# A change to a kernel

A Trainium2 kernel in raw Bass. Each change is traced through the code before it is run; then its result is given, and at the end why.

## The inputs

From the reference program:

~~~python
D_MODEL = 1024
BATCH = 1
SEQ = 128
DEPTH = 1
DEC_BATCH = 1
DEC_SEQ = 512
PAST_LEN = 128
GRID_W = 64
RMS_EPS = 1e-6
S5_WIDTH = D_MODEL // 2
S5_GROUP = 16
S5_GROUPS = S5_WIDTH // S5_GROUP
S5_STATE = 64
HG_HEADS = 4
HG_DK = 128
HG_DV = (D_MODEL // 2) // HG_HEADS
HG_WIDTH = HG_HEADS * HG_DV
HG_KW = HG_HEADS * HG_DK
HG_CHUNK = 64
N_EXPERTS = 16
N_GROUPS = 4
EXPERTS_PER_GROUP = N_EXPERTS // N_GROUPS
TOP_K = 2
D_FF = D_MODEL
MOE_BLOCK = 128
IN_COLS = S5_WIDTH + 3 * HG_KW + 2 * HG_WIDTH + 2 * D_MODEL
IN_SPLITS = (S5_WIDTH, S5_WIDTH + HG_KW, S5_WIDTH + 2 * HG_KW, S5_WIDTH + 3 * HG_KW,
             S5_WIDTH + 3 * HG_KW + HG_WIDTH, S5_WIDTH + 3 * HG_KW + 2 * HG_WIDTH,
             S5_WIDTH + 3 * HG_KW + 2 * HG_WIDTH + D_MODEL)
kernel_name = 'hybrid_s5_hgrn2_moe_diffusion_step'
~~~

The reference program's inputs, by name, type and shape:

~~~text
x_prompt: float32 [1, 128, 1024]
x_sample: float32 [1, 512, 1024]
state_s5_re: float32 [1, 1, 2, 32, 64]
state_s5_im: float32 [1, 1, 2, 32, 64]
state_hg: float32 [1, 1, 2, 4, 128, 128]
c: float32 [1, 1024]
c_ctx: float32 [1024]
w_ada: float32 [1, 1024, 6144]
b_ada: float32 [1, 6144]
norm1_w: float32 [1, 1024]
norm2_w: float32 [1, 1024]
w_in: float32 [1, 1024, 5120]
s5_lam_re: float32 [1, 2, 32, 64]
s5_lam_im: float32 [1, 2, 32, 64]
s5_log_step: float32 [1, 2, 32]
s5_b_re: float32 [1, 32, 64, 16]
s5_b_im: float32 [1, 32, 64, 16]
s5_c_re: float32 [1, 32, 16, 64]
s5_c_im: float32 [1, 32, 16, 64]
s5_d: float32 [1, 32, 16]
s5_w_glu: float32 [1, 512, 512]
s5_b_glu: float32 [1, 512]
hg_lb_logits: float32 [1, 2, 512]
hg_norm_w: float32 [1, 512]
w_br_s5: float32 [1, 512, 1024]
w_br_hg: float32 [1, 512, 1024]
w_out: float32 [1, 1024, 1024]
router_w: float32 [1024, 16]
router_b: float32 [16]
moe_w_gate: float32 [1, 16, 1024, 1024]
moe_w_up: float32 [1, 16, 1024, 1024]
moe_w_down: float32 [1, 16, 1024, 1024]
norm_f_w: float32 [1024]
~~~

## The kernel

This version passes the check below. Parts that the changes do not touch are left out, as marked.

~~~python
import itertools
import numpy as np
import concourse.bass as bass
from concourse import mybir
from contextlib import ExitStack
F32 = mybir.dt.float32
I32 = mybir.dt.int32
U8 = mybir.dt.uint8
ALU = mybir.AluOpType
ACT = mybir.ActivationFunctionType
AX = mybir.AxisListType
P = 128
D = 1024
KD = D // P
SAMPLE = 512
PROMPT = 128
TOK = SAMPLE + PROMPT
HALF = TOK // 2
CH = TOK // P
# ... lines 20 to 25 left out
GROUPS, STATE, GC = 32, 64, 16
# ... lines 27 to 32 left out
LEVELS = 7
SMALL_LEVELS = 5
# ... lines 35 to 40 stand in the diff
Y_ROWS = NBLK * MB
DFF = 1024
KF = DFF // P
STAGED = 10
# ... lines 45 to 61 left out
SMALL_COLS = _at
# ... lines 63 to 65 left out
def hybrid_step(nc, x_t, x_rows, pos_rows, small, const, masks, stream, w_out, norm_f, hg_state, router_w,
                w_gate, w_up, w_down, y_rows, s5_new, hg_new):
    ctx = ExitStack()
    with ctx:
        def sem(name):
            return ctx.enter_context(nc.semaphore(name))
        base = nc.sbuf_base
        base = (base + 63) // 64 * 64
        def at(name, offset, shape, dt=F32):
            return nc.alloc_sbuf_tensor_at(name, shape, dt, offset=base + offset)
        top = [0]
# ... lines 77 to 83 left out
        sm = put("small_params", [P, SMALL_COLS])
# ... lines 85 to 105 left out
        ring0 = top[0]
        ring = put("weight_ring", [P, RING, KD, P])
        qs0 = top[0]
# ... lines 109 to 123 left out
        end = top[0]
        top[0] = end + 2048
# ... lines 126 to 157 left out
        gates = at("gates", qs0 + 20480, [P, 2, 2, 2, HALF])
# ... lines 159 to 162 left out
        b2_row = at("shift2_row", pool0 + 8192, [P, 2, D])
        wo = at("w_out_sb", pool0 + 30720, [P, KD, D])
        xp = at("x_and_pos", pool0 + 63488, [P, 2, 2, D])
        x2 = at("x2", small_end, [P, CH, D])
        g2_row = at("gate2_row", ring0, [P, 2, D])
        nf_row = at("norm_f_row", ring0 + 8192, [P, D])
        g1_row = at("gate1_row", gone, [P, 2, D])
        h2 = at("h2", qs0 + 20480, [P, CH, D])
        h2_t = [at(f"h2_t{c}", ring0 + 12288 + 4096 * (c % 3), [P, KD, P]) for c in range(CH)]
# ... lines 172 to 178 stand in the diff
        ada_rows2 = [ada_rows, ada_rows_b]
        rt = at("router_tiles", gone, [P, 24, CH * EXPERTS])
        rcmp = at("router_compare", gone + 24 * 320, [P, 2, CH * EXPERTS * EPG])
        rint = at("router_ints", gone + 24 * 320 + 2560, [P, 80], I32)
        rw_scaled = at("router_w_scaled", end + 4096, [P, 2, KD, 32])
        rw_shift = at("router_w_shift", end + 6144, [P, KD, 2, EXPERTS])
        rbias = at("router_bias", end + 7168, [P, 2, EXPERTS])
        raw = at("router_raw", end + 7296, [P, CH, EXPERTS])
        part = at("router_parts", end + 7616, [P, 2, P])
        assert end + 7616 + 1024 <= top[0]
        rms2 = at("row_rms", gone + 24 * 320 + 2560 + 320, [P, 8 * CH])
# ... lines 190 to 208 stand in the diff
        def pair(job):
            n = job % 3
            return ps[:, 2 * n:2 * n + 2, 0:HALF]
        def pair_flat(job):
            n = job % 3
            return ps[:, 2 * n:2 * n + 2, :]
        def bank(job):
            return ps[:, 6 + job % 2, :]
        u_dram = nc.dram_tensor("u_scratch", [4, P, BLK, NB], F32, kind="Internal").ap()
        g_dram = nc.dram_tensor("g_scratch", [GROUPS, GC, BLK, NB], F32, kind="Internal").ap()
        x_sorted = nc.dram_tensor("x_sorted", [X_ROWS, D], F32, kind="Internal").ap()
        rows_dram = nc.dram_tensor("rows_dram", [64, P], F32, kind="Internal").ap()
        y_sorted = nc.dram_tensor("y_sorted", [Y_ROWS, D], F32, kind="Internal").ap()
# ... lines 222 to 235 left out
        gu_in = [sem(f"gu_in{s}") for s in range(KF)]
        dn_in = [sem(f"dn_in{s}") for s in range(KF)]
        stage_in = [sem(f"stage_in{s}") for s in range(STAGED)]
        stage_full = sem("stage_full")
        slot_free = sem("slot_free")
        slot_filled = sem("slot_filled")
        gate_free = sem("gate_free")
        route_ready = sem("route_ready")
        gu_done = sem("gu_done")
        down_done = sem("down_done")
# ... lines 246 to 264 left out
        rw_in = sem("rw_in")
        rw_ready = sem("rw_ready")
# ... lines 267 to 273 stand in the diff
        got_in = [sem(f"got_in{s}") for s in range(CH)]
# ... lines 275 to 281 stand in the diff
        y_last_ready = sem("y_last_ready")
# ... lines 283 to 303 left out
        xt_copied = sem("xt_copied")
        silu_ready = sem("silu_ready")
# ... lines 306 to 323 left out
        sel_ready = sem("sel_ready")
# ... lines 325 to 331 stand in the diff
        for name, count in (("ada1a", 2), ("ss1", 1), ("ada1b", 2), ("u", 4), ("v", 5), ("gt", 8), ("x", 8), ("ff", 4), ("fb_a", 2),
# ... lines 333 to 337 left out
        for name, count in (("ada1", 1), ("k", 4), ("att", 33), ("o", 5),
                            ("rows", 1), ("br", 32), ("wo", 16), ("prefix", 1)):
            V[name] = n
            n += count
        def par(name):
            a, m = SMALL[name]
            return sm[:, a:a + m]
# ... lines 345 to 347 left out
        def bc(ap, axis, m):
# ... lines 349 to 355 stand in the diff
        Y_ZERO = (EXPERTS - 2) * MB
        ZEROED = 16 * ((X_ROWS + P - 1) // P + (Y_ROWS - Y_ZERO + P - 1) // P - 2)
        H2_JOBS = "T0 L0 T1 L1 T2 L2 T3 L3 T4 L4".split()
        def h2_job(kind, c):
            return A["h2t"] + H2_JOBS.index(kind + str(c))
        MID_JOBS = ("Y0 B2 Y1 B3 Y2 Q0 Y3 Q1 Q2 Q3 E0 G0 G1 E1 G2 G3 E2 E3 O0 E4 O1 E5 O2 E6 "
                    "F0 F1 F2 F3 O3 R0 R1 R2 R3 E7").split()
        def mid_job(kind, n):
# ... lines 364 to 388 left out
        def _(sp):
            sp.dma_start(sm[:, :], small).then_inc(small_in, 16)
# ... lines 391 to 409 left out
            sp.wait_ge(tile_used, TILES)
            sp.dma_start(nf_row[:, :], norm_f[0:1, :].partition_broadcast(P)).then_inc(norm_f_in, 16)
            def first_expert(slots):
                for n in slots:
                    f, kind = n // 3, n % 3
                    sp.dma_start(w_slot[n][:, :, :], (w_gate, w_up, w_down)[kind][0, f, :, :, :])\
                        .then_inc(dn_in[f] if kind == 2 else gu_in[f], 16)
            sp.wait_ge(zeroed, ZEROED)
            sp.wait_ge(y_zeroed, 32)
            first_expert(range(0, 4))
            first_expert(range(17, 20))
# ... lines 421 to 431 left out
            def next_expert(n, staged):
                b = sp.value_load(rint[0:1, bass.ds(n + START, 1)], min_val=0, max_val=NBLK)
                e = sp.value_load(rint[0:1, bass.ds(n + EXPERT, 1)], min_val=0, max_val=EXPERTS - 1)
                for s in range(staged):
                    sp.wait_ge(slot_filled, n * STAGED + (s + 1 - STAGED))
                    load_staged(e, s)
                load_rest(b, e, staged)
            def load_staged(e, s):
                sp.dma_start(stage[s], (w_gate, w_up)[s % 2][bass.ds(e, 1), s // 2, :, :, :]
                             .rearrange("a p k c -> p (a k c)")).then_inc(stage_in[s], 16)
            def load_rest(b, e, staged):
                sp.wait_ge(gu_done, b * KF + (staged // 2 + 1))
                sp.sem_inc(gate_free, 1)
                for f in range(staged // 2, KF):
                    if f > staged // 2:
                        sp.wait_ge(gu_done, b * KF + (f + 1))
                    sp.dma_start(w_slot[3 * f][:, :, :], w_gate[bass.ds(e, 1), f, :, :, :]
                                 .rearrange("a p k c -> p (a k) c")).then_inc(gu_in[f], 16)
                    sp.dma_start(w_slot[3 * f + 1][:, :, :], w_up[bass.ds(e, 1), f, :, :, :]
                                 .rearrange("a p k c -> p (a k) c")).then_inc(gu_in[f], 16)
                if staged == 0:
                    for f in range(STAGED // 2):
                        sp.wait_ge(gu_in[f], 64)
                        sp.sem_inc(slot_filled, 2)
                for f in range(KF):
                    sp.wait_ge(down_done, b * KF + (f + 1))
                    sp.dma_start(w_slot[3 * f + 2][:, :, :], w_down[bass.ds(e, 1), f, :, :, :]
                                 .rearrange("a p k c -> p (a k) c")).then_inc(dn_in[f], 16)
            sp.wait_ge(act_took, h2_job("L", CH - 1) + 1)
            sp.wait_ge(route_ready, 1)
            first_b = sp.value_load(rint[0:1, START + 1:START + 2], min_val=0, max_val=NBLK)
            second = sp.value_load(rint[0:1, EXPERT + 1:EXPERT + 2], min_val=0, max_val=EXPERTS - 1)
# ... lines 464 to 472 stand in the diff
            with sp.Fori(2, EXPERTS - 1) as n:
                next_expert(n, STAGED)
# ... lines 475 to 490 left out
        def _(pool):
# ... lines 492 to 554 left out
            for c in range(CH):
                for j in range(2):
                    pool.indirect_dma_start(out=x_sorted, out_offset=bass.IndirectOffsetOnAxis(ap=dest(c, j), axis=0),
                                            in_=h2[:, c, :], in_offset=None).then_inc(x_scattered, 16)
            pool.sem_inc(y_copied, 1)
            pool.sem_inc(slot_filled, STAGED)
            pool.wait_ge(route_ready, 1)
            with pool.Fori(1, EXPERTS - 1) as n:
                b = pool.value_load(rint[0:1, bass.ds(n + START, 1)], min_val=0, max_val=NBLK)
                for s in range(STAGED):
                    f = s // 2
                    pool.wait_ge(stage_in[s], n * 16)
                    pool.sem_inc(stage_full, 1)
                    if s % 2 == 0:
                        pool.wait_ge(gu_done, b * KF + (f + 1))
                        pool.sem_inc(slot_free, 1)
                    nc.gpsimd.tensor_copy(w_slot[3 * f + s % 2][:, :, :].rearrange("p k c -> p (k c)"), stage[s])\
                        .then_inc(slot_filled, 1)
            stored = pool.value_load(rint[0:1, LAST2:LAST2 + 1], min_val=EXPERTS - 2, max_val=NBLK - 2)
            pool.wait_ge(y_stored, stored * 32 + 32)
            pool.sem_inc(blocks_done, 1)
            pool.wait_ge(blocks_done, 1)
            pool.wait_ge(slot_filled, (EXPERTS - 1) * STAGED)
            for c in range(CH):
                if c >= 2:
                    pool.wait_ge(got_used, c - 1)
                for j in range(2):
                    pool.indirect_dma_start(out=got[2 * (c % 2) + j], out_offset=None, in_=y_sorted,
# ... lines 583 to 585 left out
        def _(act):
# ... lines 587 to 609 left out
            nc.scalar.activation(rms[:, :, :], pair(A["ss1"]), ACT.Ln, scale=1.0 / D, bias=eps).then_inc(rms_log, 1)
# ... lines 611 to 623 left out
            def halves(ap):
# ... lines 625 to 639 left out
            for n in range(8):
# ... lines 641 to 648 left out
                nc.scalar.activation(xh[:, SB + 1:NB + 1, c0:c0 + 8].rearrange("p s (a i) -> p a i s", a=2), two,
                                     ACT.Copy).then_inc(act_took, 1)
# ... lines 651 to 792 left out
            take_logit(4)
# ... lines 794 to 850 stand in the diff
                nc.scalar.activation(fsq[:, :], fin[c][:, :], ACT.Square, accum_out=rms2[:, 16 + c:17 + c])\
                    .then_inc(fss_sum, 1)
                act.wait_ge(fss_sum, c + 1)
                nc.scalar.activation(rms2[:, 24 + c:25 + c], rms2[:, 16 + c:17 + c], ACT.Sqrt, scale=1.0 / D, bias=eps)\
                    .then_inc(fss_ready, 1)
        @block.vector
        def _(dve):
            steps = [0]
            vec = nc.vector
            def note(ins):
                steps[0] += 1
                ins.then_inc(dve_step, 1)
# ... lines 863 to 870 left out
            def pos_add():
                xs = x_tt[:, :, 0:SAMPLE].rearrange("p k (r c) -> p k r c", c=64)
                row = bc(par("pos_row").rearrange("p (k r) -> p k r", r=8), 3, 64)
# ... lines 874 to 878 left out
            def norm2(c):
# ... lines 880 to 887 left out
                vec.tensor_tensor(h2[:, c, :], h2[:, c, :], b2_row[:, cv, :], ALU.add).then_inc(h2_ready, 1)
# ... lines 889 to 1052 left out
            vec.nop().then_inc(scan_done, 1)
# ... lines 1054 to 1115 left out
            def take_tiles():
                for a, (c0, c1) in enumerate(TILE_CHUNKS):
# ... lines 1118 to 1120 left out
                    for j in range(4):
                        rows, to = slice(TILE * j, TILE * j + TILE), TILE * (j ^ 1)
# ... lines 1123 to 1125 left out
            def take_halves():
                for a, (c0, c1) in enumerate(HALF_CHUNKS):
# ... lines 1128 to 1130 left out
                    for j in range(2):
                        rows, to = slice(64 * j, 64 * j + 64), 64 * (1 - j)
# ... lines 1133 to 1187 left out
            vec.nop().then_inc(y_s5_ready, 1)
# ... lines 1189 to 1203 left out
            vec.nop().then_inc(dec_ready, 1)
            for j in range(4):
                rows = slice(TILE * j, TILE * j + TILE)
# ... lines 1207 to 1209 left out
            vec.nop().then_inc(att_ready, 1)
# ... lines 1211 to 1217 left out
            vec.nop().then_inc(states_ready, 1)
# ... lines 1219 to 1245 left out
            vec.nop().then_inc(row_out_ready, 1)
# ... lines 1247 to 1285 left out
            vec.nop().then_inc(raw_logit, 1)
# ... lines 1287 to 1339 left out
            cnt, ov, inc, ob, start, after = (rt[:, n, 0:16] for n in (N_CNT, N_OV, N_INC, N_OB, N_START, N_AFTER))
# ... lines 1341 to 1367 left out
            for j, n in enumerate((N_A, N_B)):
                done(vec.tensor_tensor(tile3(n), tile3(n), bc(rt[:, N_D5, 5 * j:5 * j + 5], 2, EXPERTS), ALU.is_equal))
# ... lines 1370 to 1375 stand in the diff
            done(vec.tensor_reduce(rt[:, N_T1, 0:NBLK], r1, AX.X, ALU.add))
            note(vec.tensor_copy(rint[:, 0:NBLK], rt[:, N_T1, 0:NBLK]))
            done(vec.tensor_tensor(sq2, bc(ids, 2, EXPERTS), bc(place, 1, EXPERTS), ALU.is_equal))
            done(vec.tensor_tensor(sq1, sq2, bc(start, 1, EXPERTS), ALU.mult))
            note(vec.tensor_reduce(turn, sq1, AX.X, ALU.add))
# ... lines 1381 to 1387 stand in the diff
            done(vec.tensor_scalar(rt[:, N_D5, 10:11], ob[:, 0:1], float(-MB), float(2 * MB), ALU.mult, ALU.add))
            vec.nop().then_inc(route_ready, 1)
            slots = bc(par("count")[:, 0:MB], 1, CH)
            hit1, hit2 = (rcmp[:, j, :].rearrange("p (c t) -> p c t", c=CH) for j in range(2))
            def last_places():
                done(vec.tensor_tensor(rt[:, N_A, 0:10], rt[:, N_D5, 0:10],
                                       rt[:, N_D5, 10:11].broadcast_to((P, 10)), ALU.add))
                note(vec.tensor_scalar(rt[:, N_A, 10:20], rt[:, N_A, 0:10], float(-MB), None, ALU.add))
            def last_hits(u):
                settle()
                note(vec.tensor_tensor(hit1, slots, bc(rt[:, N_A, 10 * u:10 * u + 5], 2, MB), ALU.is_equal))
                done(vec.tensor_tensor(hit2, slots, bc(rt[:, N_A, 10 * u + 5:10 * u + 10], 2, MB), ALU.is_equal))
                note(vec.tensor_tensor(hit1, hit1, bc(rt[:, N_GS, 20:25], 2, MB), ALU.mult))
                note(vec.tensor_tensor(hit2, hit2, bc(rt[:, N_GS, 25:30], 2, MB), ALU.mult))
            def last_pick(u):
                settle()
                note(vec.tensor_tensor(pick[:, u, :, 0, :], hit1, hit2, ALU.add))
                note(vec.tensor_tensor(pick[:, u, :, 1, :], hit1, hit2, ALU.add))
            last2 = dve.value_load(rint[0:1, LAST2:LAST2 + 1], min_val=EXPERTS - 2, max_val=NBLK - 2)
            def add_gathered(n):
# ... lines 1408 to 1410 left out
                row = got[2 * (c % 2) + j]
# ... lines 1412 to 1418 left out
                note(vec.tensor_tensor(x2[:, c, :], x2[:, c, :], row, ALU.add))
                if part == 3:
                    settle()
                    vec.nop().then_inc(got_used, 1)
            def take_last(u, cv):
                for half in range(2):
                    rows = slice(MB * half, MB * half + MB)
# ... lines 1426 to 1453 stand in the diff
                for _ in range(count):
                    add_gathered(added[0])
                    added[0] += 1
# ... lines 1457 to 1467 stand in the diff
                take_last(u, 1)
                dve.wait_ge(y_last_ready, 2 * u + 2)
                vec.nop().then_inc(y_copied, 1)
            for c in range(CH):
                dve.wait_ge(summed, c + 1)
                vec.tensor_tensor(fin[c][:, :].rearrange("p (a n) -> p a n", a=2), ps[:, 2 * (c % 2):2 * (c % 2) + 2, :],
# ... lines 1474 to 1478 left out
        def _(pe):
            mm = nc.tensor.matmul
# ... lines 1481 to 1520 left out
            def ada(job, t0, count):
                act_bank(job)
                for j in range(count):
                    w = tile(t0 + j)
                    for k in range(KD):
                        rows = slice(32 * (k % 4), 32 * (k % 4) + 32)
# ... lines 1527 to 1623 left out
            for n in range(4):
# ... lines 1625 to 1627 left out
                for jj in range(2):
                    j = 4 * (n // 2) + 2 * jj + g2
                    rows = slice(g2 * STATE, (g2 + 1) * STATE)
# ... lines 1631 to 1647 left out
            def s5_outputs(n):
# ... lines 1649 to 1656 left out
                for i in range(4):
                    pr = 4 * n + i
                    for ri in range(2):
                        for d in range(2):
                            col = d * 32 + ri * PAIRS + pr
                            for lo, hi in ((0, NB),) if d == 0 else ((0, SB), (SB, NB)):
                                for g2 in range(2):
                                    rows = slice(g2 * STATE, (g2 + 1) * STATE)
# ... lines 1665 to 1698 left out
            def select2(i):
# ... lines 1700 to 1702 left out
                nc.tensor.transpose(bank(job)[:, 0:P], ada_rows2[i % 2][:, 0:P], ident).then_inc(for_dve, 1)
            def out_gate(i, a):
                half_project(mid_job("O", i), T_G[i], a)
            def tile_products(name, keys, queries):
                for a, (c0, c1) in enumerate(TILE_CHUNKS):
                    job = att_job(name + str(a))
                    dve_bank(job)
                    for n, (c, h) in enumerate(itertools.product(range(c0, c1), range(HEADS))):
                        for j in range(4):
                            rows, cols = slice(TILE * j, TILE * j + TILE), slice(c * P + TILE * j, c * P + TILE * j + TILE)
# ... lines 1713 to 1723 left out
            def across(name, chunks, size):
                for a, (c0, c1) in enumerate(chunks):
                    job = att_job(name + str(a))
                    dve_bank(job)
                    for n, (c, h) in enumerate(itertools.product(range(c0, c1), range(HEADS))):
                        for j in range(P // size):
                            rows = slice(size * j, size * j + size)
# ... lines 1731 to 1774 left out
            tile_products("D", k_sum, q)
# ... lines 1776 to 1838 left out
            nc.tensor.transpose(bank(job)[0:64, 0:P], row_src[:, :], ident).then_inc(for_dve, 1)
# ... lines 1840 to 1859 left out
            pe.nop().then_inc(tile_used, owed[0])
# ... lines 1861 to 1918 left out
            mm(bank(job)[:, 0:80], con("before"), rt[:, 5, :], start=True, stop=True)
# ... lines 1920 to 2012 stand in the diff
                pe.wait_ge(y_last_ready, 2 * u + cv + 1)
                for half in range(2):
                    rows = slice(MB * half, MB * half + MB)
                    last = mm(ps[:, 2 * (c % 2) + half, :], pick_t[rows, u, c, :], y_last[rows, u, cv, :],
# ... lines 2017 to 2042 left out
        half = 1 << l
        masks[:, l] = (s // (2 * half) == t // (2 * half)) & (s // half != t // half)
    return cst, masks
def _positions():
# ... lines 2047 to 2051 left out
        return np.concatenate([np.sin(ang), np.cos(ang)], axis=-1).astype(np.float32)
    row, col = embed(SAMPLE // grid_w), embed(grid_w)
    full = np.concatenate([np.repeat(row, grid_w, axis=0), np.tile(col, (SAMPLE // grid_w, 1))], axis=-1)
    return row, col, full
def kernel(**inputs):
# ... lines 2057 to 2060 left out
    row, col, full = _positions()
# ... lines 2062 to 2068 left out
        at, n = SMALL[name]
# ... lines 2070 to 2094 left out
    fill("id16", np.tile(np.concatenate([np.eye(GC), np.zeros((GC, GC))]), (4, 1)))
    fill("count", np.arange(64)[None, :])
# ... lines 2097 to 2099 left out
    glu = glu.reshape(2, 2, P, 4, P).transpose(0, 2, 1, 3, 4).reshape(2, P, KD, P)
    br = np.concatenate([_tiles(a["w_br_s5"][0], KD), _tiles(a["w_br_hg"][0], KD)], axis=2)
    merge = np.stack([w_in[24:32], br, w_in[32:40]], axis=1).reshape(3 * KD, P, KD, P)
# ... lines 2103 to 2111 stand in the diff
        "pos_rows": full.reshape(SCH, P, D),
        "small": small,
        "const": cst,
        "masks": masks,
        "stream": stream,
        "w_out": a["w_out"][0].reshape(KD, P, D).transpose(1, 0, 2),
# ... lines 2118 to 2126 stand in the diff
    arrays, args = {}, []
    for name, x in ins.items():
        x = np.ascontiguousarray(x)
        arrays["in_" + name] = x
        args.append(nc.dram_tensor("in_" + name, x.shape, mybir.dt.from_np(x.dtype), kind="ExternalInput").ap())
    for name, shape in outs.items():
        args.append(nc.dram_tensor("out_" + name, shape, F32, kind="ExternalOutput").ap())
# ... lines 2134 to 2140 left out
~~~

## The check

Each version is built for the chip and then run in the instruction-level simulator with its race detector on. The run must end, and the outputs must be finite and agree with the reference within bounds. A version can fail by a data race, a semaphore race, a deadlock, NaN or inf, wrong values, a read of memory that it has not written, or a refusal by the build. The simulator fills memory that was never written with NaN and refuses most reads of bytes that still belong to an earlier tile. The race detector takes semaphore waits and drains, with what follows from them, as order. Queue order serves between TensorE's matmuls and transposes, except in the row-tile case below; on another engine it does not order a compute instruction's write after an earlier compute instruction's read, whatever the distance. It also counts as data races, when nothing orders them, two engines on one PSUM bank and 32-partition quadrant, reads included; two matmuls from different row tiles of one tiling mode into one bank and quadrant; and two Pool instructions in which different Q7 cores both read or both write the same 16 partitions, the cores being counted from each operand's start partition. A wait on an engine's compute instruction covers its earlier compute instructions. Most reads of SBUF or PSUM bytes last written under another tensor's name are refused, padding included.

## Change 1, to the kernel above

~~~diff
--- before.py
+++ after.py
@@ -35,6 +35,9 @@
 TILE = 32
 EXPERTS, EGROUPS, EPG = 16, 4, 4
 MB = 64
+SUB = MB // 2
+Q = 4
+QC = D // Q
 OVER = (2 * TOK - EXPERTS) // MB
 NBLK = EXPERTS + OVER
 X_ROWS = (NBLK + 2) * MB
@@ -172,7 +175,7 @@
         zero = at("zero", end, [P, 512])
         pick = at("last_tokens", ring0 + 17408, [P, 2, CH, 2, MB])
         pick0 = at("first_tokens", ring0 + 22528, [P, CH, MB])
-        pick_t = at("last_tokens_t", qs0, [P, 2, CH, P])
+        pick_t = at("last_tokens_t", end, [P, 2, CH, P])
         ada_rows = at("ada_rows", end, [P, GRP * P])
         assert base + end + 2048 <= nc.sbuf_usable_end
         ada_rows1 = [at(f"ada_rows1_{i}", pool0 + 2048 * i, [P, GRP * P]) for i in range(4)]
@@ -190,19 +193,20 @@
         rw = at("router_w_sb", gone + 24 * 320 + 2560 + 512, [P, KD, EXPERTS])
         assert gone + 24 * 320 + 2560 + 512 + 512 <= small_end
         w_slot = [at(f"expert_w{s}", end - s * 4096, [P, KD, P]) for s in range(3 * KF)]
-        x_blk = at("x_block", qs0, [P, 512])
-        x_blk_t = at("x_block_t", qs0 + 2048, [P, KD, MB])
-        act_t = at("act_t", qs0 + 4096, [P, KF, MB])
-        y_blk = at("y_block", qs0 + 6144, [P, 512])
-        silu = at("silu_tmp", qs0 + 8192, [P, 2, 256])
-        acts = at("activations", qs0 + 10240, [P, 2, 256])
+        w_pair = [at(f"expert_w_pair{k}", end - (3 * k + 1) * 4096, [P, 2, D]) for k in range(KF)]
+        x_blk = at("x_block", qs0, [P, 2, QC])
+        x_blk_t = at("x_block_t", qs0 + 2048, [P, 2, KD, SUB])
+        act_t = at("act_t", qs0 + 4096, [P, KF, 2, SUB])
+        y_blk = at("y_block", qs0 + 6144, [P, 2, QC])
+        silu = at("silu_tmp", qs0 + 8192, [P, 2, QC])
+        acts = at("activations", qs0 + 10240, [P, 2, QC])
         y_last = at("y_last", qs0 + 12288, [P, 2, 2, 512])
         got = [at(f"gathered{i}", qs0 + 20480 + i * 4096, [P, D])[:, :] for i in range(4)]
         b_at = SMALL["b_re"][0]
         y_last_rows = y_last[:, :, :, :].rearrange("p u v n -> p (u v n)")
-        stage = [at("staged0", end + 4096, [P, D])[:, :], sm[:, b_at:b_at + D], at("staged2", ring0 + 12288, [P, D])[:, :],
+        stage = [at("staged0", end + 5120, [P, D])[:, :], sm[:, b_at:b_at + D], at("staged2", ring0 + 12288, [P, D])[:, :],
                  y_last_rows[:, 0:D], y_last_rows[:, D:2 * D], at("staged5", qs0 + 36864, [P, D])[:, :]] + got
-        assert end + 8192 <= top[0] and len(stage) == STAGED and qs0 + 40960 <= end - 23 * 4096
+        assert end + 9216 <= top[0] and len(stage) == STAGED and qs0 + 40960 <= end - 23 * 4096
         fin = [at(f"final{i}", pool0 + (10 + i) * 4096, [P, D]) for i in range(CH)]
         fsq = at("final_sq", pool0 + 15 * 4096, [P, D])
         ps = ctx.enter_context(nc.psum_tensor("ps", [P, 8, 512], F32))
@@ -267,7 +271,6 @@
         raw_logit = sem("raw_logit")
         x_blk_in = sem("x_blk_in")
         y_copied = sem("y_copied")
-        xt_done = sem("xt_done")
         y_stored = sem("y_stored")
         y_zeroed = sem("y_zeroed")
         blocks_done = sem("blocks_done")
@@ -275,7 +278,6 @@
         pick_ready = sem("pick_ready")
         pick0_ready = sem("pick0_ready")
         picked0 = sem("picked0")
-        picked0_copied = sem("picked0_copied")
         pick_turned = sem("pick_turned")
         pick_taken = sem("pick_taken")
         got_used = sem("got_used")
@@ -325,7 +327,7 @@
         c_zeroed = sem("c_zeroed")
         xs_ready = sem("xs_ready")
         prod_ready = sem("prod_ready")
-        act_turned = sem("act_turned")
+        half_done = sem("half_done")
         act_ready = sem("act_ready")
         n = 0
         A = {}
@@ -349,7 +351,7 @@
             shape = list(ap.shape)
             return ap.unsqueeze(axis).broadcast_to(tuple(shape[:axis] + [m] + shape[axis:]))
         ident, ones = con("ident"), con("ones")
-        TOTAL, DEST = NBLK, NBLK + 1
+        DEST = NBLK
         START = DEST + 2 * CH
         EXPERT = START + EXPERTS
         LAST2 = EXPERT + EXPERTS
@@ -464,9 +466,10 @@
             for s in range(STAGED - 5):
                 load_staged(second, s)
             sp.wait_ge(x_scattered, 16 * 2 * CH)
-            sp.wait_ge(xt_done, 1)
-            for g in range(2):
-                sp.dma_start(x_blk[MB * g:MB * g + MB, :], x_sorted[MB:2 * MB, 512 * g:512 * g + 512]).then_inc(x_blk_in, 16)
+            for h in range(2):
+                sp.dma_start(x_blk[:, h, :], x_sorted[MB + SUB * h:MB + SUB * h + SUB, :].rearrange("t (q c) -> q t c", q=Q))\
+                    .then_inc(x_blk_in, 16)
+            sp.wait_ge(picked0, 1)
             for s in range(STAGED - 5, STAGED):
                 load_staged(second, s)
             load_rest(first_b, second, STAGED)
@@ -794,57 +797,41 @@
             nc.scalar.activation(rms2[:, 33:34], eps, ACT.Sigmoid)
             act.wait_ge(raw_logit, 1)
             nc.scalar.activation(rt[:, 0, :], raw[:, :, :].rearrange("p c e -> p (c e)"), ACT.Sigmoid).then_inc(logit_in, 1)
-            def copy_x():
-                nc.scalar.activation(x_blk_t[:, :, :].rearrange("p (g j) t -> p g j t", g=2),
-                                     ps[:, 6, :].rearrange("p (j g t) -> p g j t", j=4, g=2), ACT.Copy).then_inc(xt_copied, 1)
             act.wait_ge(zeroed, ZEROED)
             act.wait_ge(y_zeroed, 32)
             act.sem_inc(y_stored, 32)
-            act.wait_ge(picked0, 1)
-            nc.scalar.activation(x_blk[:, :], ps[:, 5, :], ACT.Copy).then_inc(picked0_copied, 1)
-            act.wait_ge(xt_done, 1)
-            copy_x()
-            def take_gates(a):
-                nc.scalar.activation(silu[:, a, :], ps[:, 2 * a, 0:256], ACT.Silu).then_inc(silu_ready, 1)
-            def copy_act(a):
-                nc.scalar.activation(act_t[:, 4 * a:4 * a + 4, :].rearrange("p f t -> p (f t)"), ps[:, 5 + 2 * a, 0:256],
-                                     ACT.Copy).then_inc(act_ready, 1)
+            def take_gates(h):
+                nc.scalar.activation(silu[:, h, :], ps[:, h, QC:2 * QC], ACT.Silu).then_inc(silu_ready, 1)
             def load_x(row):
-                for g in range(2):
-                    act.dma_start(x_blk[MB * g:MB * g + MB, :], x_sorted[bass.ds(row, MB), 512 * g:512 * g + 512])\
+                for h in range(2):
+                    act.dma_start(x_blk[:, h, :], x_sorted[bass.ds(row + SUB * h, SUB), :].rearrange("t (q c) -> q t c", q=Q))\
                         .then_inc(x_blk_in, 16)
             act.wait_ge(route_ready, 1)
             last2 = act.value_load(rint[0:1, LAST2:LAST2 + 1], min_val=EXPERTS - 2, max_val=NBLK - 2)
             with act.Fori(0, NBLK) as i:
                 with act.If(i < last2):
-                    for a in range(2):
-                        act.wait_ge(gu_done, i * KF + (4 * a + 4))
-                        take_gates(a)
-                        act.wait_ge(act_turned, i * 2 + (a + 1))
-                        copy_act(a)
-                    act.wait_ge(xt_done, i + 2)
-                    copy_x()
+                    act.wait_ge(half_done, i + 1)
+                    take_gates(0)
+                    act.wait_ge(gu_done, i * KF + KF)
+                    take_gates(1)
+                    act.wait_ge(xt_copied, i + 2)
                     load_x(i * MB + 2 * MB)
                     act.wait_ge(y_copied, i + 2)
-                    for half in range(2):
-                        act.dma_start(y_sorted[bass.ds(i * MB, MB), 512 * half:512 * half + 512],
-                                      y_blk[MB * half:MB * half + MB, :]).then_inc(y_stored, 16)
+                    for h in range(2):
+                        act.dma_start(y_sorted[bass.ds(i * MB + SUB * h, SUB), :].rearrange("t (q c) -> q t c", q=Q),
+                                      y_blk[:, h, :]).then_inc(y_stored, 16)
                 act.nop()
             for u in range(2):
-                for a in range(2):
-                    act.wait_ge(gu_done, last2 * KF + (u * KF + 4 * a + 4))
-                    take_gates(a)
-                    act.wait_ge(act_turned, last2 * 2 + (2 * u + a + 1))
-                    copy_act(a)
-                act.wait_ge(xt_done, last2 + (u + 2))
-                copy_x()
-                load_x(last2 * MB + (u + 2) * MB)
-            act.wait_ge(x_blk_in, last2 * 32 + 96)
-            act.wait_ge(pick_turned, 1)
-            turned = pick_t[:, :, :, :].rearrange("p u c t -> p (u c t)")
-            nc.scalar.activation(turned[:, 0:512], ps[:, 7, :], ACT.Copy)
-            nc.scalar.activation(turned[:, 512:1024], ps[:, 5, :], ACT.Copy)
-            nc.scalar.activation(turned[:, 1024:1280], ps[:, 6, 0:256], ACT.Copy).then_inc(pick_taken, 1)
+                act.wait_ge(half_done, last2 + (u + 1))
+                take_gates(0)
+                act.wait_ge(gu_done, last2 * KF + (u * KF + KF))
+                take_gates(1)
+                if u == 0:
+                    act.wait_ge(pick_turned, 1)
+                    turned = pick_t[:, :, :, :].rearrange("p u c t -> p (u c t)")
+                    nc.scalar.activation(turned[:, 0:512], ps[:, 7, :], ACT.Copy)
+                    nc.scalar.activation(turned[:, 512:1024], ps[:, 5, :], ACT.Copy)
+                    nc.scalar.activation(turned[:, 1024:1280], ps[:, 6, 0:256], ACT.Copy).then_inc(pick_taken, 1)
             nc.scalar.activation(rms2[:, 32:33], eps, ACT.Sqrt)
             for c in range(CH):
                 act.wait_ge(x3_ready, c + 1)
@@ -1370,6 +1357,8 @@
                 done(vec.tensor_tensor(rt[:, n, :], rt[:, n, :], rt[:, N_W, :], ALU.mult))
                 done(vec.tensor_reduce(rt[:, N_GS, 20 + 5 * j:25 + 5 * j], tile3(n), AX.X, ALU.add))
             vec.tensor_copy(rint[:, DEST:DEST + 2 * CH], rt[:, N_D5, 0:10]).then_inc(dest_ready, 1)
+            dve.wait_ge(picked0, 1)
+            vec.transpose(x_blk_t[:, :, :, :].rearrange("p h k t -> p (h k t)"), ps[:, 5, :]).then_inc(xt_copied, 1)
             own = bc(par("count")[:, 0:NBLK], 2, EXPERTS)
             r1 = rcmp[:, :, :].rearrange("p a n -> p (a n)")[:, 0:NBLK * EXPERTS].rearrange("p (j e) -> p j e", j=NBLK)
             done(vec.tensor_tensor(r1, own, bc(after, 1, NBLK), ALU.is_ge))
@@ -1381,7 +1370,6 @@
             done(vec.tensor_tensor(sq2, sq2, bc(ids, 1, EXPERTS), ALU.mult))
             done(vec.tensor_reduce(key, sq2, AX.X, ALU.add))
             done(vec.tensor_reduce(ob[:, 0:1], after, AX.X, ALU.max))
-            note(vec.tensor_copy(rint[:, TOTAL:TOTAL + 1], ob[:, 0:1]))
             note(vec.tensor_copy(rint[:, EXPERT:EXPERT + EXPERTS], key))
             done(vec.tensor_scalar(rint[:, START:START + EXPERTS], turn, -1.0, None, ALU.add))
             note(vec.tensor_scalar(rint[:, LAST2:LAST2 + 1], ob[:, 0:1], -2.0, None, ALU.add))
@@ -1426,28 +1414,41 @@
                     last = vec.tensor_tensor(y_last[rows, u, cv, :], ps[rows, 4, :],
                                              g2_row[rows, cv, 512 * half:512 * half + 512], ALU.mult)
                 last.then_inc(y_last_ready, 1)
-            def take_prod(a):
-                vec.tensor_tensor(acts[:, a, :], silu[:, a, :], ps[:, 2 * a + 1, 0:256], ALU.mult).then_inc(prod_ready, 1)
-            for a in range(2):
-                dve.wait_ge(silu_ready, a + 1)
-                take_prod(a)
-                if a == 0:
+            def take_prod(h):
+                vec.tensor_tensor(acts[:, h, :], silu[:, h, :], ps[:, h, 0:QC], ALU.mult).then_inc(prod_ready, 1)
+            def turn_act(h):
+                vec.transpose(act_t[:, :, h, :], acts[:, h, :].rearrange("p (j l) -> p j l", l=SUB)).then_inc(act_ready, 1)
+            def turn_x():
+                vec.transpose(x_blk_t[:, :, :, :].rearrange("p h k t -> p (h k t)"),
+                              x_blk[:, :, :].rearrange("p h c -> p (h c)")).then_inc(xt_copied, 1)
+            for h in range(2):
+                dve.wait_ge(silu_ready, h + 1)
+                take_prod(h)
+                dve.wait_ge(prod_ready, h + 1)
+                turn_act(h)
+                if h == 0:
                     last_places()
-                last_hits(a)
-                last_pick(a)
+                last_hits(h)
+                last_pick(h)
             settle()
             vec.nop().then_inc(pick_ready, 1)
+            dve.wait_ge(x_blk_in, 32)
+            turn_x()
             dve.wait_ge(down_done, KF)
             dve.wait_ge(y_stored, 32)
-            vec.tensor_copy(y_blk[:, :], ps[:, 4, :]).then_inc(y_copied, 1)
+            vec.tensor_copy(y_blk[:, :, :].rearrange("p h c -> p (h c)"), ps[:, 4, :]).then_inc(y_copied, 1)
             with dve.Fori(1, NBLK) as i:
                 with dve.If(i < last2):
-                    for a in range(2):
-                        dve.wait_ge(silu_ready, i * 2 + (a + 1))
-                        take_prod(a)
+                    for h in range(2):
+                        dve.wait_ge(silu_ready, i * 2 + (h + 1))
+                        take_prod(h)
+                        dve.wait_ge(prod_ready, i * 2 + (h + 1))
+                        turn_act(h)
+                    dve.wait_ge(x_blk_in, i * 32 + 32)
+                    turn_x()
                     dve.wait_ge(down_done, i * KF + KF)
                     dve.wait_ge(y_stored, i * 32 + 32)
-                    vec.tensor_copy(y_blk[:, :], ps[:, 4, :]).then_inc(y_copied, 1)
+                    vec.tensor_copy(y_blk[:, :, :].rearrange("p h c -> p (h c)"), ps[:, 4, :]).then_inc(y_copied, 1)
                 dve.nop()
             added = [0]
             def add_some(count):
@@ -1457,11 +1458,16 @@
             dve.wait_ge(gate2_in, 16)
             for u, (ahead, beside, behind) in enumerate(((0, 0, 6), (3, 6, 5))):
                 add_some(ahead)
-                dve.wait_ge(silu_ready, last2 * 2 + (2 * u + 1))
-                take_prod(0)
-                add_some(beside)
-                dve.wait_ge(silu_ready, last2 * 2 + (2 * u + 2))
-                take_prod(1)
+                for h in range(2):
+                    dve.wait_ge(silu_ready, last2 * 2 + (2 * u + h + 1))
+                    take_prod(h)
+                    dve.wait_ge(prod_ready, last2 * 2 + (2 * u + h + 1))
+                    turn_act(h)
+                    if h == 0:
+                        add_some(beside)
+                if u == 0:
+                    dve.wait_ge(x_blk_in, last2 * 32 + 32)
+                    turn_x()
                 add_some(behind)
                 dve.wait_ge(down_done, last2 * KF + (u * KF + KF))
                 take_last(u, 0)
@@ -1920,93 +1926,90 @@
             mm(bank(job)[:, 80:160], ones, rt[:, 5, :], start=True, stop=True).then_inc(for_dve, 1)
             pe.wait_ge(h2_ready, CH)
             pe.wait_ge(pick0_ready, 1)
-            def turn_x():
-                for j in range(4):
-                    last = nc.tensor.transpose(ps[:, 6, j * P:(j + 1) * P], x_blk[:, j * P:(j + 1) * P], ident)
-                last.then_inc(xt_done, 1)
-            def gates(s):
-                half, kp = s // 4, s % 4
-                for k2 in range(2):
-                    for w in range(2):
-                        rows = w_slot[3 * s + w][:, :, :].rearrange("p k c -> p (k c)")
-                        for g in range(2):
-                            at_col = 512 * k2 + 256 * g
-                            last = mm(ps[MB * g:MB * g + MB, 2 * half + w, 0:256], x_blk_t[:, 2 * kp + k2, :],
-                                      rows[:, at_col:at_col + 256], start=(kp == 0 and k2 == 0), stop=(kp == 3 and k2 == 1))
-                last.then_inc(gu_done, 1)
-            def turn_act(a):
-                for j in range(2):
-                    last = nc.tensor.transpose(ps[:, 5 + 2 * a, j * P:(j + 1) * P], acts[:, a, j * P:(j + 1) * P], ident)
-                last.then_inc(act_turned, 1)
-            def down(f):
+            def gates(h, k):
+                for g in range(Q):
+                    last = mm(ps[SUB * g:SUB * g + SUB, h, :].rearrange("p (w c) -> p w c", w=2), x_blk_t[:, h, k, :],
+                              w_pair[k][:, :, QC * g:QC * g + QC], start=(k == 0), stop=(k == KD - 1))
+                if h == 1:
+                    last.then_inc(gu_done, 1)
+                elif k == KD - 1:
+                    last.then_inc(half_done, 1)
+            def down(h, j):
+                for g in range(Q):
+                    last = mm(ps[SUB * g:SUB * g + SUB, 4, QC * h:QC * h + QC], act_t[:, j, h, :],
+                              w_slot[3 * j + 2][:, 2 * g:2 * g + 2, :].rearrange("p k c -> p (k c)"),
+                              start=(j == 0), stop=(j == KF - 1))
+                if h == 1:
+                    last.then_inc(down_done, 1)
+            def down_both(j):
                 for half in range(2):
-                    last = mm(ps[MB * half:MB * half + MB, 4, :], act_t[:, 4 * (f // 4) + 2 * (f % 2) + f // 2 % 2, :],
-                              w_slot[3 * f + 2][:, 4 * half:4 * half + 4, :].rearrange("p k c -> p (k c)"),
-                              start=(f == 0), stop=(f == KF - 1))
+                    last = mm(ps[MB * half:MB * half + MB, 4, :], act_t[:, j, :, :].rearrange("p h t -> p (h t)"),
+                              w_slot[3 * j + 2][:, 4 * half:4 * half + 4, :].rearrange("p k c -> p (k c)"),
+                              start=(j == 0), stop=(j == KF - 1))
                 last.then_inc(down_done, 1)
             pe.wait_ge(act_took, h2_job("L", CH - 1) + 1)
-            for c in range(CH):
-                for g in range(2):
-                    last = mm(ps[MB * g:MB * g + MB, 5, :], pick0[:, c, :], h2[:, c, 512 * g:512 * g + 512],
-                              start=(c == 0), stop=(c == CH - 1))
+            for h in range(2):
+                for c in range(CH):
+                    for q4 in range(Q):
+                        last = mm(ps[SUB * q4:SUB * q4 + SUB, 5, QC * h:QC * h + QC], pick0[:, c, SUB * h:SUB * h + SUB],
+                                  h2[:, c, QC * q4:QC * q4 + QC], start=(c == 0), stop=(c == CH - 1))
             last.then_inc(picked0, 1)
-            pe.wait_ge(picked0_copied, 1)
-            turn_x()
             pe.wait_ge(xt_copied, 1)
-            for s in range(KF):
-                pe.wait_ge(gu_in[s], 32)
-                gates(s)
-                if s == 4:
-                    pe.wait_ge(prod_ready, 1)
-                    turn_act(0)
-            for f in range(KF):
-                if f == 2:
-                    pe.wait_ge(prod_ready, 2)
-                    turn_act(1)
-                if f % 4 == 0:
-                    pe.wait_ge(act_ready, f // 4 + 1)
-                pe.wait_ge(dn_in[f], 16)
-                down(f)
-                if f == KF - 2:
-                    pe.wait_ge(x_blk_in, 32)
-                    turn_x()
+            for k in range(KD):
+                pe.wait_ge(gu_in[k], 32)
+                gates(0, k)
+            for k in range(KD):
+                gates(1, k)
+            for h in range(2):
+                pe.wait_ge(act_ready, h + 1)
+                for j in range(KF):
+                    if h == 0:
+                        pe.wait_ge(dn_in[j], 16)
+                    down(h, j)
             pe.wait_ge(route_ready, 1)
-            blocks = pe.value_load(rint[0:1, TOTAL:TOTAL + 1], min_val=EXPERTS, max_val=NBLK)
+            last2 = pe.value_load(rint[0:1, LAST2:LAST2 + 1], min_val=EXPERTS - 2, max_val=NBLK - 2)
+            def wait_gates(e, k):
+                if k < STAGED // 2:
+                    pe.wait_ge(slot_filled, e * STAGED + (2 * k + 2))
+                else:
+                    pe.wait_ge(gu_in[k], e * 32 + 32)
             with pe.Fori(1, NBLK) as i:
-                with pe.If(i < blocks):
+                with pe.If(i < last2):
                     e = pe.value_load(rint[0:1, bass.ds(i, 1)], min_val=0, max_val=EXPERTS - 1)
                     pe.wait_ge(xt_copied, i + 1)
-                    for s in range(KF):
-                        if s < STAGED // 2:
-                            pe.wait_ge(slot_filled, e * STAGED + (2 * s + 2))
-                        else:
-                            pe.wait_ge(gu_in[s], e * 32 + 32)
-                        gates(s)
-                        if s == 4:
-                            pe.wait_ge(prod_ready, i * 2 + 1)
-                            turn_act(0)
-                    for f in range(KF):
-                        if f == 2:
-                            pe.wait_ge(prod_ready, i * 2 + 2)
-                            turn_act(1)
-                        if f % 4 == 0:
-                            pe.wait_ge(act_ready, i * 2 + (f // 4 + 1))
-                        pe.wait_ge(dn_in[f], e * 16 + 16)
-                        if f == 0:
-                            pe.wait_ge(y_copied, i + 1)
-                        if f == KF // 2:
-                            pe.wait_ge(x_blk_in, i * 32 + 32)
-                        down(f)
-                        if f == KF // 2:
-                            turn_x()
+                    for k in range(KD):
+                        wait_gates(e, k)
+                        gates(0, k)
+                    for k in range(KD):
+                        gates(1, k)
+                    pe.wait_ge(act_ready, i * 2 + 1)
+                    pe.wait_ge(y_copied, i + 1)
+                    for j in range(KF):
+                        pe.wait_ge(dn_in[j], e * 16 + 16)
+                        down(0, j)
+                    pe.wait_ge(act_ready, i * 2 + 2)
+                    for j in range(KF):
+                        down(1, j)
                 pe.nop()
-            pe.wait_ge(pick_ready, 1)
-            pe.wait_ge(xt_copied, blocks + 1)
-            pe.nop()
-            for n in range(2 * CH):
-                last = nc.tensor.transpose(ps[:, (7, 5, 6)[n // 4], (n % 4) * P:(n % 4 + 1) * P],
-                                           pick[:, n // CH, n % CH, :, :].rearrange("p a t -> p (a t)"), ident)
-            last.then_inc(pick_turned, 1)
+            for u in range(2):
+                e = pe.value_load(rint[0:1, bass.ds(last2 + u, 1)], min_val=0, max_val=EXPERTS - 1)
+                pe.wait_ge(xt_copied, last2 + (u + 1))
+                for k in range(KD):
+                    wait_gates(e, k)
+                    gates(0, k)
+                for k in range(KD):
+                    gates(1, k)
+                if u == 0:
+                    pe.wait_ge(pick_ready, 1)
+                    for n in range(2 * CH):
+                        last = nc.tensor.transpose(ps[:, (7, 5, 6)[n // 4], (n % 4) * P:(n % 4 + 1) * P],
+                                                   pick[:, n // CH, n % CH, :, :].rearrange("p a t -> p (a t)"), ident)
+                    last.then_inc(pick_turned, 1)
+                pe.wait_ge(act_ready, last2 * 2 + (2 * u + 2))
+                pe.wait_ge(y_copied, last2 + (u + 1))
+                for j in range(KF):
+                    pe.wait_ge(dn_in[j], e * 16 + 16)
+                    down_both(j)
             pe.wait_ge(pick_taken, 1)
             def add_last(c, u):
                 cv = 0 if c < SCH else 1
@@ -2103,9 +2106,8 @@
     mid = [ada[16:20], glu[0:1], ada[20:24], glu[1:2], ada[24:32], w_in[20:21], ada[32:36], w_in[21:22], ada[36:40],
            w_in[22:23], ada[40:44], w_in[23:24], ada[44:48]]
     stream = np.concatenate([ada[0:16], w_in[0:4], w_in[16:20], w_in[8:16], w_in[4:8]] + mid + [merge], axis=0)
-    def expert_cols(w):
-        halves = w.reshape(EXPERTS, 4, 2, P, 2, 512).transpose(0, 4, 1, 3, 2, 5)
-        return np.ascontiguousarray(halves).reshape(EXPERTS, KF, P, KD, P)
+    def expert_rows(w):
+        return np.ascontiguousarray(w.reshape(EXPERTS, Q, KD, SUB, D).transpose(0, 2, 1, 3, 4)).reshape(EXPERTS, KF, P, KD, P)
     ins = {
         "x_t": x_all.T.reshape(KD, P, TOK).transpose(1, 0, 2),
         "x_rows": x_all.reshape(CH, P, D),
@@ -2118,9 +2120,9 @@
         "norm_f": a["norm_f_w"].reshape(1, D),
         "hg_state": a["state_hg"][0, 0],
         "router_w": a["router_w"].reshape(KD, P, EXPERTS).transpose(1, 0, 2),
-        "w_gate": expert_cols(a["moe_w_gate"][0]),
-        "w_up": expert_cols(a["moe_w_up"][0]),
-        "w_down": a["moe_w_down"][0].reshape(EXPERTS, KF, P, KD, P),
+        "w_gate": expert_rows(a["moe_w_gate"][0]),
+        "w_up": expert_rows(a["moe_w_up"][0]),
+        "w_down": expert_rows(a["moe_w_down"][0]),
     }
     outs = {"y_rows": (CH, P, D), "s5_new": (P, SLOT), "hg_new": (2, HEADS, P, P)}
     nc = bacc.Bacc("TRN2", target_bir_lowering=False, num_devices=1)
~~~

### Trace

1. The diff, hunk by hunk.
- Constants: `SUB`=32, `Q`=4, `QC`=256 appear.
- `pick_t` moves from `qs0` to `end`.
- New tensors `w_pair[k]` at `end - (3*k+1)*4096`, [P, 2, D]. `x_blk`, `x_blk_t`, `act_t` and `y_blk` are reshaped at the same offsets. `staged0` moves to `end + 5120`.
- Semaphores `xt_done`, `picked0_copied` and `act_turned` go; `half_done` comes. `TOTAL` goes, so `DEST` = NBLK.
- SP: `x_blk` loads lose the `xt_done` wait; `picked0` is waited before the last five staged loads.
- ACT: the PSUM copies of x and activations go; `take_gates(h)` reads bank h, and `load_x` and the y stores take the quartered layout.
- DVE: 32x32 transposes `turn_x` and `turn_act`, and a first transpose of bank 5.
- PE: gates over h and k in banks 0 and 1, down in bank 4, the last two blocks peeled out of the loop.
- Host: `expert_rows` for all three expert weights.

2. Is the quartered layout numerically consistent? `x_blk[:, h, :]` puts token 32h+t, column 256q+c on partition 32q+t. A 32x32 block transpose with c = 32k+l gives `x_blk_t[32q+l, h, k, t]`, feature 256q+32k+l. `expert_rows` reshapes the row index as (Q, KD, SUB) and transposes it to (KD, Q, SUB): slot k, partition 32q+l holds row 256q+32k+l. These agree. The gate output sits at partition 32g+t, column c, meaning FF index 256g+c; its transpose is `act_t[32g+l, j, h, t]`, matching slot j of `w_down`. The layout is sound.

3. Which half of the bank is the gate? `w_slot[3k+1]` (up) is at `end - (3k+1)*4096`, and `w_slot[3k]` (gate) is 4096 bytes above. `w_pair[k]` spans 8192 bytes per partition, so w=0 is up and w=1 is gate. `take_gates` reads columns 256:512 and `take_prod` reads 0:256. The selection matches.

4. Are the PSUM groups safe? In `gates`, each g writes quadrant g of bank h, 512 fp32, one full bank, with start at k=0. In `down`, h=0 finishes j=7 before h=1 starts in the same quadrants at columns 256:512. The Trainium skill's PSUM page says a first matmul clears bits and not data, so the finished columns 0:256 survive. The initial pick uses the same order in bank 5. No partial sum is lost.

5. Do PE writes collide with readers? Block i reads bank 0 through ACT after `half_done` i+1 while PE writes bank 1, a different bank. Bank 0 is rewritten only after PE waits on `act_ready` i*2+1, which follows `prod_ready` and the product. Bank 4 is guarded by `y_copied` i+1. Bank 5 was read by the DVE before `xt_copied` reached 1; the later pick transposes follow that wait. No conflict is found here.

6. Do the SBUF reuses hold? `acts[:, h, :]` is rewritten one block later: the old `turn_act` read raises `act_ready`, PE waits, then `half_done`, `silu_ready` and the DVE wait follow. `act_t` is rewritten after that same `half_done`, issued after the earlier down matmuls, and TensorE completes matmuls in order. `x_blk_t` is rewritten after `silu_ready` for h=1, hence after `gu_done` for all of `gates(1, k)`. Each reuse has a chain.

7. Do the counts meet? For the first block `xt_copied` is 1, and SP raises `x_blk_in` to 32; `turn_x` raises `xt_copied` to 2. ACT at i=0 waits for 2, loads row 128 and brings `x_blk_in` to 64; the DVE at i=1 waits 1*32+32=64. At last2 the DVE waits last2*32+32, which SP plus last2 loads supply. `gu_done` per block is 8, since only h=1 increments. `down_done` is 8 by `down(1, j)` or `down_both`. The PE loop covers i < last2, and u=0,1 cover last2 and last2+1. No count is short.

8. Can the new `dve.wait_ge(picked0, 1)` close a cycle? PE reaches `picked0` after `h2_ready` and `pick0_ready`. The printed DVE lines from `dest_ready` to the end of routing do not raise `pick0_ready`, so its source is in left-out lines and cannot be placed exactly. Nothing printed shows a cycle.

9. Who writes `w_pair`, under that name? The only appearances are its allocation and the read `w_pair[k][:, :, QC * g:QC * g + QC]` in `gates`. The writers are `sp.dma_start(w_slot[n][:, :, :], ...)` for the first expert, the same tensors in `load_rest`, and the Pool `nc.gpsimd.tensor_copy(w_slot[3 * f + s % 2]...)`. These go to `expert_w{s}`, separate tensors from `alloc_sbuf_tensor_at`. Could `w_pair` be a view of them? It is not: `at` allocates it under its own name `expert_w_pair{k}`, overlapping two others. For k=0 its bytes are `end-4096` to `end+4096`, last written as `expert_w1` and `expert_w0`. The check refuses most reads of bytes last written under another tensor's name. The old code read `w_slot[3 * s + w]` under the writing name.

10. When is it met? PE waits `gu_in[0]` at 32, so both loads have landed under `expert_w0` and `expert_w1`; then `gates(0, 0)` reads `expert_w_pair0`. This is the first expert matmul, on every schedule. Nothing writes the pair name before it.

11. Is there another name problem? `pick_t` is written by ACT and read by PE as `last_tokens_t`; 5120 bytes from `end` finish where `staged0` begins, but they cover `expert_w0`'s neighbourhood only from `end` up. `expert_w0` itself runs from `end` to `end+4096`, so `pick_t` overlaps it; it is written after `gates` of the first last block. Block last2+1 may use an expert whose gate weights are in slot 0, already loaded there. `gates(0, 0)` with u=1 then reads bytes that ACT may have overwritten: a second concern, much later, depending on whether the two blocks share an expert or a fresh load lands in between.

12. Forecast: the naming fault is certain on every schedule and comes first, in block 0; the `pick_t` overlap comes only near the end. The run should be refused at the first read of `expert_w_pair0`.

Verdict before the run: it reads memory that it has not written, or goes out of bounds (chance of passing: 10 in 100).

### Result

The version read memory that it had not written, or went out of bounds.

~~~text
RuntimeError: Attempt to read data for sbuf tensor expert_w_pair0_174 (id: 131) accessed memory that's potentially conflicting with
  - expert_w0_150 (line 78, 
~~~

## Trying a fix

Step 9 found this: `expert_w_pair0_174` (id 131) is the tensor read, and `expert_w0_150` (line 78) holds bytes under its own name; the message is cut there. Gate and up slots must be views of `w_pair`. Step 11's `pick_t` overlap also needs moving, off slot 0.

~~~diff
--- before.py
+++ after.py
@@ -176,5 +176,5 @@
         pick = at("last_tokens", ring0 + 17408, [P, 2, CH, 2, MB])
         pick0 = at("first_tokens", ring0 + 22528, [P, CH, MB])
-        pick_t = at("last_tokens_t", end, [P, 2, CH, P])
+        pick_t = at("last_tokens_t", end + 4096, [P, 2, CH, P])
         ada_rows = at("ada_rows", end, [P, GRP * P])
         assert base + end + 2048 <= nc.sbuf_usable_end
@@ -193,6 +193,7 @@
         rw = at("router_w_sb", gone + 24 * 320 + 2560 + 512, [P, KD, EXPERTS])
         assert gone + 24 * 320 + 2560 + 512 + 512 <= small_end
-        w_slot = [at(f"expert_w{s}", end - s * 4096, [P, KD, P]) for s in range(3 * KF)]
         w_pair = [at(f"expert_w_pair{k}", end - (3 * k + 1) * 4096, [P, 2, D]) for k in range(KF)]
+        w_slot = [w_pair[s // 3][:, 1 - s % 3, :].rearrange("p (k c) -> p k c", c=P) if s % 3 < 2
+                  else at(f"expert_w{s}", end - s * 4096, [P, KD, P]) for s in range(3 * KF)]
         x_blk = at("x_block", qs0, [P, 2, QC])
         x_blk_t = at("x_block_t", qs0 + 2048, [P, 2, KD, SUB])
~~~

Writes and reads of gate and up weights now share one name, at unchanged addresses. `pick_t` takes `end + 4096` to `end + 9216`, inside the asserted space. It overlays `staged0`, whose last Pool read precedes `slot_filled` 150, the PE wait, `pick_turned` and the ACT write. That rests on the last expert using no staging, likely from the `staged == 0` branch. Left-out users of `w_slot` or a hidden second fault remain the risk. Chance of passing: 76 in 100.

The patched version passed the check.

The pass confirms that the read under the pair's name was the reported fault; the patched version was not run on a chip. For that fault the patch only quiets the check; moving `pick_t` changes the program and cures a separate overlap, though neither hunk ran alone. "must be views of `w_pair`" is too strong: PE could read the `w_slot` names in separate matmuls, with `start` set only on the first one into each bank and quadrant. The forecast's account of the last expert guessed at left-out lines. Nothing is given up.

## Why change 1 failed

The stated check refuses most reads of bytes last written under another tensor's name. Before the change, `gates` read `w_slot[3 * s + w]`, the same tensors that SP and Pool write. In the printed lines the repair leaves the weights' addresses, values and waits as change 1 had them: for this fault it changes no byte. A chip has no tensor names, and the semaphore already orders the load before the read, so only the checker objects to this read (not run on a chip).

The `pick_t` overlap is a different kind of fault: bytes that a later matmul still reads as weights may not take another value in between. Before the change `pick_t` lay at `qs0`, clear of the weights, and was written after both last blocks' gates. At `end + 4096` all but its first 1024 bytes lie over `staged0`, whose loads Pool has copied out: `slot_filled` at 150 covers those copies, and PE waits for it before `pick_turned`.

The trace in hindsight. The forecast was right. Step 9 decided it, by asking who writes the bytes under the name `w_pair`; step 10 placed the refusal at the first gate matmul.

Step 8 rested on left-out lines for the source of `pick0_ready`. The patch leaves that wait alone, and the patched version ends, so it closes no cycle there.

Step 11's second fault was not tested by the first run, which stopped earlier, nor alone by the second. `pick_t` takes 2 * 5 * 128 * 4 = 5120 bytes from `end`, and `expert_w0` takes the first 4096 of them. ACT writes it after the first peeled block's gates, and PE waits for `pick_taken` only after both blocks, so the second block's slot-0 gate weights were at risk. The patched version lacks this overlap, as `pick_t` begins at `end + 4096`.

To carry over. When a change adds a second raw tensor over bytes that other tensors' loads fill, check that each read goes through the allocation under whose name its bytes were last written, or a view of it; right addresses and waits alone do not satisfy this checker.
